# Transformer layers with grouped attention, feed-forward, mLSTM and pooled mixing

A Trainium2 kernel in raw Bass, and a series of changes to it. Each change is traced through the code, then its result is given.

The sync engine streams weight chunks into a ring of four `raw` slots. The Scalar engine copies each chunk to `w_hi`, the Vector engine forms the remainder `w_lo`, and TensorE multiplies with both parts, so a product with a weight chunk is summed from three matmuls. The chunk pipeline is ordered by `raw_ready`, `hi_ready`, `lo_ready` and `chunks_done`, with the splits running `AHEAD`, three chunks, in front of the matmuls. Each `splits` or `gemm` call walks its chunks in slots, and the normalisation, bias, attention and mLSTM steps are hung on chosen slots. Outputs gather in two PSUM sets that the Vector engine empties under `taken`, while the four `misc` banks `m[0]` to `m[3]` serve the side steps under semaphores of their own.

## The inputs

The reference program's inputs, by name, type and shape:

~~~text
x: float32 [1, 256, 2048]
rel_bias: float32 [32, 16]
mix_norm_g: float32 [1, 2048]
ffn_norm_g: float32 [1, 2048]
final_norm_g: float32 [2048]
nsa_w_in: float32 [1, 2048, 5168]
nsa_w_out: float32 [1, 2048, 2048]
cmp_pos_k: float32 [1, 32, 128]
cmp_w1_k: float32 [1, 4096, 256]
cmp_w2_k: float32 [1, 256, 128]
cmp_pos_v: float32 [1, 32, 128]
cmp_w1_v: float32 [1, 4096, 256]
cmp_w2_v: float32 [1, 256, 128]
s5_A_re: float32 [0, 128, 64]
s5_A_im: float32 [0, 128, 64]
s5_log_dt: float32 [0, 128]
s5_B_re: float32 [0, 128, 64, 16]
s5_B_im: float32 [0, 128, 64, 16]
s5_C_re: float32 [0, 128, 16, 64]
s5_C_im: float32 [0, 128, 16, 64]
s5_D: float32 [0, 2048]
s5_w_glu: float32 [0, 2048, 4096]
ffn_w_in: float32 [1, 2048, 11264]
ffn_w_out: float32 [1, 5632, 2048]
norm_pre_w_2: float32 [1, 2048]
w_in_2: float32 [1, 2048, 16400]
mlstm_i_bias_2: float32 [1, 8]
mlstm_f_bias_2: float32 [1, 8]
qk_conv_w_2: float32 [1, 4, 4096]
qk_conv_b_2: float32 [1, 4096]
mlstm_norm_w_2: float32 [1, 2048]
pool_w_2: float32 [1, 4, 256, 256]
pool_scale_2: float32 [1, 1024]
w_proj_mlstm_2: float32 [1, 2048, 2048]
w_proj_pool_2: float32 [1, 1024, 2048]
w_out_2: float32 [1, 2048, 2048]
norm_post_w_2: float32 [1, 2048]
~~~

## The kernel

This version passes the check below. Parts that the changes do not touch are left out, as marked.

~~~python
import math
from contextlib import ExitStack, contextmanager
import numpy as np
import concourse.bass as bass
from concourse import mybir
F32 = mybir.dt.float32
F32R = mybir.dt.float32r
ACT = mybir.ActivationFunctionType
ALU = mybir.AluOpType
P = 128
S = 256
D = 2048
TT = S // P
KT = D // P
HEADS, GROUPS, DH = 16, 4, 128
HPG = HEADS // GROUPS
CB, CS = 32, 16
NC = (S - CB) // CS + 1
BUCKETS, MAX_DIST = 32, 128
FF = 5632
FKT = FF // P
CH = 2 * DH
MH, MD = 8, 256
POOLS = (2, 4, 8, 16)
PG = 256
EPS = 1e-6
NEG = -1e30
BLK, FT = 512, 4
CC = 1024
NB = KT // 2
ND = FKT // 2
RING = 4
AHEAD = 3
NUP = FF // BLK
NML = 6 * NB
NMG = 3 * NB + NB // 2
C_KV = 0
C_G1 = C_KV + 6 * NB
C_CMP = C_G1 + 1
C_Q = C_CMP + 2 * NB
C_OUT = C_Q + 4 * NB
C_UP = C_OUT + 4 * NB
C_DOWN = C_UP + 2 * NUP * NB
C_ML = C_DOWN + 4 * ND
C_MG = C_ML + 1 + 4 * NML
C_WO = C_MG + 4 * NMG
CHUNKS = C_WO + 4 * NB
B_KV, B_G1, B_CMP, B_Q, B_OUT, B_UP = 0, 6, 7, 9, 13, 17
B_DOWN = B_UP + 2 * NUP
B_ML = B_DOWN + 4
B_MG = B_ML + 1 + 4 * 6
B_WO = B_MG + 4 * 4
TRI = P + S
O_SEL, O_CMP, O_WIN = 0, TRI, TRI + 32
PCOLS = O_WIN + TRI
Q_CONV, K_CONV, N_W, P_SC, P_W = 0, 20, 40, 44, 46
P_BAND = P_W + TT * PG
CUR = P_BAND + TT * S
MIX, FFN, FINAL, PRE, POST = range(5)
WARM_UP = 27
ATT_SLOTS = 12
ML_LINKS = 20
def real(gi, n):
    return n < HPG and (not isinstance(gi, int) or gi * HPG + n >= 0)
# ... lines 65 to 70 left out
    def at(self, j):
        return self.base + j if self.n == 0 else self.i * self.n + (self.base + j)
    def slot(self, j):
        return (self.base + j) % RING
    def lap(self, j):
        lap = (self.base + j) // RING
        return lap if self.n == 0 else self.i * (self.n // RING) + lap
    def exists(self, j):
        return self.n != 0 or self.base + j < CHUNKS
    def after_first_lap(self, j):
        return self.n != 0 or self.base + j >= RING
class Chain:
    def __init__(self, engine, done):
        self.engine, self.done, self.start, self.k, self.i, self.per = engine, done, 0, 0, 0, 0
# ... lines 85 to 90 left out
    def loop(self, start, end, per):
        self.start, self.k = self.start + self.k, 0
        with self.engine.Fori(start, end) as i:
            self.i, self.per = i, per
            self.start -= start * per
            yield i
            assert self.k == per, (self.k, per)
        self.start, self.k, self.i, self.per = self.start + end * per, 0, 0, 0
def program(nc, d):
    ctx = ExitStack()
    def sb(name, shape, dt=F32, scope=ctx):
        return scope.enter_context(nc.sbuf_tensor(name, shape, dt))
    def sem(name):
        return ctx.enter_context(nc.semaphore(name))
# ... lines 105 to 199 left out
    sets = [ctx.enter_context(nc.psum_tensor(f"set{n}", [P, 2 * BLK], F32)) for n in range(2)]
    m = [ctx.enter_context(nc.psum_tensor(f"misc{n}", [P, BLK], F32)) for n in range(4)]
    u_dram = nc.dram_tensor("u_dram", [HEADS, 2 * S], F32, kind="Internal").ap()
# ... lines 203 to 207 left out
    gains_in, small_in = sem("gains_in"), sem("small_in")
    consts, ones_ready = sem("consts"), sem("ones_ready")
    dve_own, act_own, pool_own = sem("dve_own"), sem("act_own"), sem("pool_own")
    xh_ready, x_ready = sem("xh_ready"), sem("x_ready")
    hg_ready = sem("hg_ready")
    stats_ready, stats_sum = sem("stats_ready"), sem("stats_sum")
    var_ready, rms_ready = sem("var_ready"), sem("rms_ready")
    rel_done, u_ready, u_out, bias_in = sem("rel_done"), sem("u_ready"), sem("u_out"), sem("bias_in")
    flip_done, bias_ready = sem("flip_done"), sem("bias_ready")
    gates_sig, gates_done, gates_ready = sem("gates_sig"), sem("gates_done"), sem("gates_ready")
    blk_in_ready, blk_h_ready, blk_ready = sem("blk_in_ready"), sem("blk_h_ready"), sem("blk_ready")
    hid_ready, hid_done, hid_copied, kvc_sum, kvc_ready = sem("hid_ready"), sem("hid_done"), sem("hid_copied"), sem("kvc_sum"), sem("kvc_ready")
    q_ready, vg_ready, bg_in = sem("q_ready"), sem("vg_ready"), sem("bg_in")
    scores_done, masked, exps_done = sem("scores_done"), sem("masked"), sem("exps_done")
    share_ready, probs_ready = sem("share_ready"), sem("probs_ready")
    pt_done, pt_ready, o_done, o_ready = sem("pt_done"), sem("pt_ready"), sem("o_done"), sem("o_ready")
    up_sig, up_prod, fh_ready, f_ready = sem("up_sig"), sem("up_prod"), sem("fh_ready"), sem("f_ready")
    cur_in, cur_free, decay_in = sem("cur_in"), sem("cur_free"), sem("decay_in")
    z_sig, pool_done, pool_ready, mix_done = sem("z_sig"), sem("pool_done"), sem("pool_ready"), sem("mix_done")
    yb_made, ybh_ready, yb_ready = sem("yb_made"), sem("ybh_ready"), sem("yb_ready")
    conv_ready, conv_sig, qkv_ready = sem("conv_ready"), sem("conv_sig"), sem("qkv_ready")
    gt_done, g2_pre, g2_log, g2_f, f_done, g_ready, g_row_done, g_row_ready, g_bc_done, decay_arg, decay_ready = (
        sem("gt_done"), sem("g2_pre"), sem("g2_log"), sem("g2_f"), sem("f_done"), sem("g_ready"), sem("g_row_done"),
        sem("g_row_ready"), sem("g_bc_done"), sem("decay_arg"), sem("decay_ready"))
    ms_done, mp_ready, mpt_done, mpt_ready = sem("ms_done"), sem("mp_ready"), sem("mpt_done"), sem("mpt_ready")
# ... lines 233 to 241 left out
    def row(n):
        return rms[:, n, 0:S]
    def rows(n, count=FT):
        return row(n).unsqueeze(1).to_broadcast([P, count, S])
    def col(n, t):
        return rms[:, n, S + t:S + t + 1]
    def flat(ap):
        return ap.rearrange("p a b -> p (a b)")
    block = ctx.enter_context(nc.Block())
    def ml_block(i, b):
        if isinstance(i, int) and i == 0 and b == 0:
            return Pos(C_ML), B_ML
        number = B_ML + 1 + b
        return Pos(C_ML + 1 + b * NB, i, NML), (number + 6 * i if isinstance(i, int) else i * 6 + number)
    def ml_set(i, b):
        return (B_ML + (0 if isinstance(i, int) and i == 0 and b == 0 else 1) + b) % 2
    @block.sync
    def _(sp):
        def load(c, slot):
            sp.dma_start(raw[slot][:, :], d["weights"][c]).then_inc(raw_ready[slot], 16)
        def load_x(n):
            sp.dma_start(h[:, 4 * n:4 * n + 4, :],
                         d["x"][4 * n:4 * n + 4].rearrange("k p s -> p k s")).then_inc(x_in[n], 16)
        load(0, 0)
        load_x(0)
        load_x(1)
        load(1, 1)
        load_x(2)
        load(2, 2)
        load_x(3)
        load(3, 3)
        with sp.Fori(1, CHUNKS // RING) as i:
            for n in range(RING):
                sp.wait_ge(lo_ready, i * RING + (n - RING + 1))
                load(i * RING + n, n)
        for c in range(CHUNKS // RING * RING, CHUNKS):
            sp.wait_ge(lo_ready, c - RING + 1)
            load(c, c % RING)
        for n, ready, count in ((0, y_ready, 1), (1, y_ready, 2), (2, y2_ready, 1), (3, y_ready, 3)):
            sp.wait_ge(ready, count)
            sp.dma_start(d["out"][4 * n:4 * n + 4].rearrange("k p s -> p k s"),
                         y_t[:, 4 * n:4 * n + 4, :]).then_inc(y_out, 16)
        sp.wait_ge(y_out, 64)
    @block.gpsimd
    def _(pool):
        own = Chain(pool, pool_own)
        g = nc.gpsimd
        pool.dma_start(gains[:, :, :], d["gains"]).then_inc(gains_in, 16)
        for dst, name in ((rel[0:BUCKETS, :], "rel"), (ohd[:, :], "ohd"),
                          (w2[:, :, :, :], "w2"), (pos[:, :, :], "pos"), (valid[:, :], "valid")):
# ... lines 292 to 299 left out
        def squares(src, k, first):
# ... lines 301 to 304 left out
            else:
                own.link(g.tensor_tensor(sq[:, 0, :], sq[:, 0, :], sq[:, 1, :], ALU.add))
                last = g.tensor_tensor(stat[:, k, :], stat[:, k, :], sq[:, 0, :], ALU.add)
            last.then_inc(stats_ready, 1)
        for n in range(4):
            pool.wait_ge(x_in[n], 16)
            if n:
                pool.wait_ge(stats_ready, n)
            squares(h[:, 4 * n:4 * n + 4, :], 0, n == 0)
        pool.wait_ge(u_ready, 1)
# ... lines 315 to 323 left out
        def load_bias(gi):
            pool.dma_start(bias_g[:, :, :], bias[:, bass.ds(gi * HPG, HPG), :]).then_inc(bg_in, 16)
        def group(gi, first=False, last_group=False):
            for n in range(HPG):
                if n == 1:
                    if not first:
                        pool.wait_ge(o_done, gi * HPG)
                    for b in range(2):
                        g.tensor_copy(v_g[:, b, :, :], v_sw[:, b, :, bass.ds(gi * DH, DH)])
                    g.tensor_copy(v_cg[:, :], v_c[:, gi, :]).then_inc(vg_ready, 1)
                if n == HPG - 1 and not last_group:
                    pool.wait_ge(masked, gi * HPG + HPG)
# ... lines 336 to 353 left out
        with own.loop(1, 4, 3) as n:
            pool.wait_ge(taken, n + (B_OUT + 1))
            pool.wait_ge(stats_ready, n + 4)
            squares(h[:, bass.ds(n * 4, 4), :], 0, False)
        pool.wait_ge(rms_ready, 2)
        pool.wait_ge(hg_ready, 1)
        squares(h[:, 0:4, :], 0, True)
        pool.wait_ge(stats_ready, 9)
        squares(f_a[:, :, :], 1, True)
        with own.loop(1, 4, 6) as n:
            pool.wait_ge(hg_ready, n + 1)
            pool.wait_ge(stats_ready, n * 2 + 8)
            squares(h[:, bass.ds(n * 4, 4), :], 0, False)
            pool.wait_ge(stats_ready, n * 2 + 9)
            squares(f_a[:, :, :], 1, False)
        pool.wait_ge(chunks_done, C_ML)
# ... lines 370 to 374 left out
        with pool.Fori(1, 4) as i:
            pool.wait_ge(cur_free, i)
            g.tensor_copy(dec[:, :, :], decay[:, bass.ds(i * 2, 2), :]).then_inc(dec_ready, 1)
            pool.dma_start(cur[:, :], d["cur"][i]).then_inc(cur_in, 16)
        pool.wait_ge(taken, B_WO + 1)
        pool.wait_ge(rms_ready, 4)
        squares(out_t[:, 0:4, :], 0, True)
        with own.loop(1, 3, 3) as n:
            pool.wait_ge(taken, n + (B_WO + 1))
            pool.wait_ge(stats_ready, n + 16)
            squares(out_t[:, bass.ds(n * 4, 4), :], 0, False)
        pool.wait_ge(rms_ready, 5)
        pool.wait_ge(y_scaled, 3)
        part = y_t[:, 2 * FT:3 * FT, :]
        own.link(g.tensor_tensor(part, part, rows(POST), ALU.mult))
        g.tensor_tensor(part, part, h[:, 2 * FT:3 * FT, :], ALU.add).then_inc(y2_ready, 1)
    @block.scalar
    def _(act):
        own = Chain(act, act_own)
        a = nc.scalar.activation
        def split(at, j):
            if not at.exists(j):
                return
            act.wait_ge(raw_ready[at.slot(j)], (at.lap(j) + 1) * 16)
            if at.after_first_lap(j):
                act.wait_ge(chunks_done, at.at(j) - (RING - 1))
            a(w_hi[at.slot(j)][:, :], raw[at.slot(j)][:, :], ACT.Copy).then_inc(hi_ready, 1)
        def splits(at, count, extras=None):
            for j in range(count):
                split(at, j + AHEAD)
                if extras and j in extras:
                    extras[j]()
        def operand(kt, n, first):
            gain = gain2[:, kt] if n is None else gains[:, n, kt]
            a(x_hi[:, kt, :], h[:, kt, :], ACT.Copy, scale=gain).then_inc(xh_ready, 1)
        def root(n, count):
            act.wait_ge(var_ready, count)
            a(rms[:, n, :], rtmp[:, :], ACT.Sqrt).then_inc(rms_ready, 1)
        start = Pos(C_KV)
        act.wait_ge(gains_in, 16)
        split(start, 0)
        for n in range(4):
            act.wait_ge(x_in[n], 16)
            for kt in range(4 * n, 4 * n + 4):
                operand(bass.ds(kt, 1), MIX, True)
                if kt % 4 == 1 and n + 1 < AHEAD:
                    split(start, n + 1)
        def take_bias(half):
            act.wait_ge(flip_done, half + 1)
            for n in range(4):
                head = half * 8 + 2 * n
                last = a(bias[:, head:head + 2, 0:S], m[n][:, :].rearrange("p (a s) -> p a s", a=2), ACT.Copy)
            last.then_inc(bias_ready, 1)
        splits(Pos(C_KV), NB, {6: lambda: root(MIX, 1)})
        splits(Pos(C_KV + NB), NB, {2: lambda: take_bias(0), 5: lambda: take_bias(1)})
        for n in range(2):
            def blk_high(n=n):
                act.wait_ge(blk_in_ready, 2 * n + 2)
                a(blk_hi[:, n, :, :].rearrange("p l c -> p (l c)"),
                  blk_in[:, :, :, :].rearrange("p l g c -> p (l g c)"), ACT.Copy).then_inc(blk_h_ready, 1)
            splits(Pos(C_KV + 2 * NB, n, NB), NB, {2: blk_high})
        for n in range(2):
            splits(Pos(C_KV + 4 * NB, n, NB), NB)
        def gate_sigmoid():
            act.wait_ge(taken, B_G1 + 1)
            a(g_sig[:, :], g_sig[:, :], ACT.Sigmoid).then_inc(gates_sig, 1)
        splits(Pos(C_G1), 1)
# ... lines 442 to 454 left out
        def take_pt(gi, n):
# ... lines 456 to 460 left out
            a(prob_t[:, 1, :], m[3][:, 0:TRI], ACT.Copy)
            a(prob_ct[:, P:S], m[3][0:NC, TRI:BLK], ACT.Copy).then_inc(pt_ready, 1)
        def attention(gi, slot):
            n = slot // 2
# ... lines 465 to 469 left out
        def attentions(gi, slots=NB):
            return {s: lambda s=s: attention(gi, s) for s in range(slots)}
# ... lines 472 to 475 left out
        def out_operand(n):
            for f in range(FT):
                act.wait_ge(taken, n + (B_OUT + 1))
                operand(bass.ds(n * FT + f, 1), FFN, False)
# ... lines 480 to 484 left out
        def up(i, first):
# ... lines 486 to 489 left out
            act.wait_ge(up_prod, i + 1)
            a(f_hi[:, bass.ds(i * FT, FT), :], f_b[:, :, :], ACT.Copy).then_inc(fh_ready, 1)
        up(0, True)
        with act.Fori(1, NUP) as i:
            up(i, False)
        with act.Fori(0, 2) as i:
            for b in range(2):
                splits(Pos(C_DOWN + b * ND, i, 2 * ND), ND)
                act.wait_ge(taken, i * 2 + (B_DOWN + b + 1))
                for f in range(FT):
                    operand(bass.ds(i * (2 * FT) + (b * FT + f), 1), None, False)
        def zg_sigmoid(i):
            act.wait_ge(taken, i * 6 + (B_ML + 7))
            a(t2[:, :, :], t1[:, :, :], ACT.Sigmoid).then_inc(zg_sig, 1)
        def ya_high(i):
            act.wait_ge(ya_made, i + 1)
            a(ya_hi[:, bass.ds(i * FT, FT), :], hn, ACT.Copy).then_inc(yah_ready, 1)
        def mlstm(i, first):
            splits(ml_block(i, 0)[0], NB, {6: lambda: root(FINAL, 3)} if first else
                   {0: lambda: zg_sigmoid(i - 1), 2: lambda: ya_high(i - 1)})
            if first:
                root(PRE, 4)
            act.wait_ge(taken, ml_block(i, 0)[1] + 1)
            a(t2[:, 0:2, :], t1[:, 2:4, :], ACT.Sigmoid).then_inc(z_sig, 1)
            if first:
                splits(Pos(C_ML + NB), 1)
            def softplus():
                act.wait_ge(g2_pre, 1)
                own.link(a(g_t[:, 1, :, :], g_t[:, 0, :, :], ACT.Exp))
                a(g_t[:, 1, :, :], g_t[:, 1, :, :], ACT.Ln, bias=1.0).then_inc(g2_log, 1)
            def yb_high():
                act.wait_ge(yb_made, i + 1)
                a(yb_hi[:, bass.ds(i * 2, 2), :], t2[:, 2:4, :], ACT.Copy).then_inc(ybh_ready, 1)
            def conv_sigmoid(n):
                act.wait_ge(conv_ready, i * 2 + (n + 1))
                a(t2[:, :, :], t1[:, :, :], ACT.Sigmoid).then_inc(conv_sig, 1)
            def decays(pair):
                act.wait_ge(decay_arg, 1)
                for k in (2 * pair, 2 * pair + 1):
                    for t in range(TT):
                        part = decay[:, k, t * P:(t + 1) * P + t * P]
                        last = a(part, part, ACT.Exp, bias=g_max[:, k, t:t + 1])
                if pair == MH // 2 - 1:
                    last = a(emm[:, :, :], emm[:, :, :], ACT.Exp)
                last.then_inc(decay_ready, 1)
            splits(ml_block(i, 1)[0], NB, {5: yb_high} | ({2: softplus} if first else {}))
            splits(ml_block(i, 2)[0], NB, {4: lambda: conv_sigmoid(0)})
            decay_steps = {k: lambda k=k: decays(k) for k in range(MH // 2)} if first else {}
            splits(ml_block(i, 3)[0], NB, {4: lambda: conv_sigmoid(1)} | decay_steps)
            def take_pmt(n):
                act.wait_ge(mpt_done, i * 2 + (n + 1))
                a(pm_t[:, :], m[1][:, 0:TRI], ACT.Copy).then_inc(mpt_ready, 1)
            def square(n):
                act.wait_ge(mh_ready, i * 2 + (n + 1))
                a(t2[:, 2 * n:2 * n + 2, :], hn[:, 2 * n:2 * n + 2, :], ACT.Square).then_inc(mh_sq, 1)
            def head_root(n):
                act.wait_ge(mn_var, i * 2 + (n + 1))
                a(t1[:, 2 + n, :], t1[:, n, :], ACT.Sqrt).then_inc(mn_root, 1)
            splits(ml_block(i, 4)[0], NB, {4: lambda: take_pmt(0), 6: lambda: square(0)})
            act.wait_ge(taken, ml_block(i, 4)[1] + 1)
            a(oz[:, :, :], t1[:, :, :], ACT.Sigmoid).then_inc(o_sig, 1)
            splits(ml_block(i, 5)[0], NB, {0: lambda: take_pmt(1), 3: lambda: square(1), 4: lambda: head_root(0),
                                           6: lambda: head_root(1)})
        mlstm(0, True)
        with act.Fori(1, 4) as i:
            mlstm(i, False)
        zg_sigmoid(3)
        ya_high(3)
        with act.Fori(0, 4) as i:
            splits(Pos(C_MG, i, NMG), NB)
            act.wait_ge(taken, i * 4 + (B_MG + 1))
            a(m_a[:, :, :], m_a[:, :, :], ACT.Sigmoid).then_inc(ga_sig, 1)
            splits(Pos(C_MG + NB, i, NMG), NB)
            act.wait_ge(taken, i * 4 + (B_MG + 2))
            a(m_b[:, :, :], m_b[:, :, :], ACT.Sigmoid).then_inc(gb_sig, 1)
            splits(Pos(C_MG + 2 * NB, i, NMG), NB)
            splits(Pos(C_MG + 3 * NB, i, NMG), NB // 2)
            act.wait_ge(mg_made, i + 1)
            a(m_hi[:, bass.ds(i * FT, FT), :], m_t[:, :, :], ACT.Copy).then_inc(mh2_ready, 1)
        def scale_y(n):
            act.wait_ge(taken, B_WO + n + 1)
            for kt in range(n * FT, (n + 1) * FT):
                last = a(y_t[:, kt, :], out_t[:, kt, :], ACT.Copy, scale=gains[:, POST, kt:kt + 1])
            last.then_inc(y_scaled, 1)
        for n in range(4):
            splits(Pos(C_WO + n * NB), NB, {2: lambda n=n: scale_y(n - 1)} if n else None)
        act.wait_ge(stats_ready, 19)
        for k in range(2):
            act.wait_ge(taken, B_WO + 4 + k)
            a(sq[:, 2 * k:2 * k + 2, :], out_t[:, 3 * FT + 2 * k:3 * FT + 2 * k + 2, :], ACT.Square).then_inc(out_sq, 1)
        root(POST, 5)
        scale_y(3)
    @block.vector
    def _(dve):
        own = Chain(dve, dve_own)
        v = nc.vector
        tt, stt = v.tensor_tensor, v.scalar_tensor_tensor
        def split(at, j):
            if not at.exists(j):
                return
            dve.wait_ge(hi_ready, at.at(j) + 1)
            s = at.slot(j)
            tt(w_lo[s][:, :], raw[s][:, :], w_hi[s][:, :].bitcast(F32), ALU.subtract).then_inc(lo_ready, 1)
        def splits(at, count, extras=None, urgent=None):
            for j in range(count):
                if urgent and j in urgent:
                    urgent[j]()
                split(at, j + AHEAD)
                if extras and j in extras:
                    extras[j]()
            dve.wait_ge(chunks_done, at.at(count))
        def psum(number):
            return sets[number % 2][:, :].rearrange("p (f s) -> p f s", f=FT)
        def operand(kt, n, count):
            gain = gain2[:, kt] if n is None else gains[:, n, kt]
            dve.wait_ge(xh_ready, count)
            stt(x_lo[:, kt, :], h[:, kt, :], gain, x_hi[:, kt, :].bitcast(F32),
                ALU.mult, ALU.subtract).then_inc(x_ready, 1)
        def variance(count, bank=0, width=S + TT):
            dve.wait_ge(stats_sum, count)
            own.link(v.tensor_scalar(rtmp[:, 0:width], m[bank][:, 0:width], 1.0 / D, EPS, ALU.mult, ALU.add))
            v.reciprocal(rtmp[:, 0:width], rtmp[:, 0:width]).then_inc(var_ready, 1)
        v.memset(ones[:, :], 1.0).then_inc(ones_ready, 1)
        start = Pos(C_KV)
# ... lines 614 to 616 left out
        for n in range(4):
            for kt in range(4 * n, 4 * n + 4):
                operand(bass.ds(kt, 1), MIX, kt + 1)
                if kt % 4 == 1 and n + 1 < AHEAD:
                    split(start, n + 1)
        def take(number, dst, norm, scale=None):
            if scale is None:
                tt(dst, psum(number), rows(norm), ALU.mult).then_inc(taken, 1)
            else:
                stt(dst, psum(number), scale, rows(norm), ALU.mult, ALU.mult).then_inc(taken, 1)
        def take_tokens(number, dsts, norm, width=BLK):
            for t in range(TT):
                last = v.tensor_scalar(dsts[t], sets[number % 2][:, t * width:t * width + dsts[t].shape[-1]],
                                       col(norm, t), None, ALU.mult)
            last.then_inc(taken, 1)
        def relative():
            dve.wait_ge(rel_done, 1)
            v.tensor_copy(u_row[:, :], m[3][0:HEADS, :]).then_inc(u_ready, 1)
        splits(Pos(C_KV), NB, {2: relative, 5: lambda: variance(1)})
        dve.wait_ge(rms_ready, 1)
        dve.wait_ge(u_out, 16)
        take(B_KV, kv_c[:, 0, :, :], MIX)
        splits(Pos(C_KV + NB), NB)
        take(B_KV + 1, kv_c[:, 1, :, :], MIX)
        for n in range(2):
            def blk_input(n=n):
                dve.wait_ge(taken, B_KV + n + 1)
                if n == 0:
                    dve.wait_ge(small_in, 80)
                for half in range(2):
                    src = kv_c[:, n, :, :].rearrange("p g (c l) -> p l g c", l=CS)[:, :, :, half:half + NC]
# ... lines 648 to 661 left out
        splits(Pos(C_G1), 1)
        tt(g_sig[:, :], sets[B_G1 % 2][0:3 * HEADS, 0:S], rms[0:3 * HEADS, MIX, 0:S], ALU.mult).then_inc(taken, 1)
        def gates_out():
            dve.wait_ge(gates_done, 1)
# ... lines 666 to 674 left out
        def hidden():
            dve.wait_ge(hid_done, 1)
            v.tensor_copy(hid[:, :, :, :].rearrange("p n f c -> p (n f c)"),
                          m[2][:, 0:4 * GROUPS * NC]).then_inc(hid_copied, 1)
        def compressed():
            dve.wait_ge(kvc_sum, 1)
            v.tensor_copy(k_c[:, :, :].rearrange("p g c -> p (g c)"), m[0][:, 0:GROUPS * NC])
            v.tensor_copy(v_c[:, :, :].rearrange("p g d -> p (g d)"), m[1][0:NC, :]).then_inc(kvc_ready, 1)
        def mask_scores(gi, n):
            head = gi * HPG + n
            if n == 0:
                dve.wait_ge(bg_in, gi * 16 + 16)
            dve.wait_ge(scores_done, head + 1)
            if not (isinstance(gi, int) and gi * HPG + n < 2):
# ... lines 689 to 720 left out
        def heads_out(gi, slots=NB):
            return {2 * n: lambda n=n: take_head(gi, n - 3) for n in range((slots + 1) // 2) if real(gi, n - 3)}
# ... lines 723 to 727 left out
        def softmaxes(gi, slots=NB):
            return {2 * n + 1: lambda n=n: softmax_step(gi, n) for n in range(slots // 2)}
# ... lines 730 to 743 left out
        def first_out():
            dve.wait_ge(chunks_done, C_OUT + 14)
            out_block(B_OUT, 0)
# ... lines 747 to 756 left out
            def gated():
                dve.wait_ge(up_sig, i + 1)
                own.link(tt(f_a[:, :, :], f_a[:, :, :], f_b[:, :, :], ALU.mult))
# ... lines 760 to 769 left out
        def down(i, b):
# ... lines 771 to 773 left out
            dve.wait_ge(taken, i * 2 + (B_DOWN + b + 1))
            dve.wait_ge(stats_ready, i * 4 + (8 + 2 * b))
            for f in range(FT):
                kt = bass.ds(i * (2 * FT) + (b * FT + f), 1)
# ... lines 778 to 782 left out
        with dve.Fori(0, 2) as i:
            down(i, 0)
            down(i, 1)
        def second_variance():
            dve.wait_ge(rms_ready, 3)
            own.link(tt(rtmp[:, :], rms[:, FINAL, :], rms[:, FINAL, :], ALU.mult))
            own.link(tt(rtmp[:, :], rtmp[:, :], m[1][:, 0:S + TT], ALU.mult))
            own.link(v.tensor_scalar(rtmp[:, :], rtmp[:, :], 1.0 / D, EPS, ALU.mult, ALU.add))
            v.reciprocal(rtmp[:, :], rtmp[:, :]).then_inc(var_ready, 1)
        def zg_times_z(i):
            dve.wait_ge(taken, i * 6 + (B_ML + 7))
            own.link(tt(hn, hn, t1[:, :, :], ALU.mult))
        def zg_times_sigmoid(i):
            dve.wait_ge(zg_sig, i + 1)
            tt(hn, hn, t2[:, :, :], ALU.mult).then_inc(ya_made, 1)
        def ya_low(i):
            dve.wait_ge(yah_ready, i + 1)
            kts = bass.ds(i * FT, FT)
            tt(ya_lo[:, kts, :], hn, ya_hi[:, kts, :].bitcast(F32), ALU.subtract).then_inc(ya_ready, 1)
        def mlstm(i, first):
            at, number = ml_block(i, 0)
            the_set = ml_set(i, 0)
            splits(at, NB, {5: lambda: variance(4), 7: second_variance} if first else
                   {0: lambda: zg_times_z(i - 1), 1: lambda: zg_times_sigmoid(i - 1), 3: lambda: ya_low(i - 1)})
            if first:
                dve.wait_ge(rms_ready, 4)
                own.link(tt(rms[:, PRE, :], rms[:, PRE, :], rms[:, FINAL, :], ALU.mult))
            for t in range(TT):
                v.tensor_scalar(t1[:, t, :], sets[the_set][:, t * PG:(t + 1) * PG], col(PRE, t), None, ALU.mult)
            tt(t1[:, 2:4, :], sets[the_set][:, BLK:].rearrange("p (f s) -> p f s", f=2), rows(PRE, 2),
               ALU.mult).then_inc(taken, 1)
            if first:
                splits(Pos(C_ML + NB), 1)
                tt(g_fm[:, :], sets[(B_ML + 1) % 2][0:2 * MH, 0:S], rms[0:2 * MH, PRE, 0:S], ALU.mult).then_inc(taken, 1)
            def z_silu():
                dve.wait_ge(z_sig, i + 1)
                own.link(tt(t1[:, 2:4, :], t1[:, 2:4, :], t2[:, 0:2, :], ALU.mult))
# ... lines 820 to 826 left out
            def log_forget():
                dve.wait_ge(g2_log, 1)
                stt(g_t[:, 0, :, :], g_pre[:, :, MH:2 * MH], 0.0, g_t[:, 1, :, :], ALU.min, ALU.subtract).then_inc(g2_f, 1)
# ... lines 830 to 834 left out
            def row_copy():
                dve.wait_ge(g_row_done, 1)
                v.tensor_copy(g_row, m[2][0:MH, 0:S]).then_inc(g_row_ready, 1)
# ... lines 838 to 853 left out
            def take_pooled():
                dve.wait_ge(pool_done, i + 1)
                v.tensor_copy(flat(t2[:, 0:2, :]), m[0][:, :]).then_inc(pool_ready, 1)
# ... lines 857 to 867 left out
            def take_conv_input(b):
                tt(cq[:, :, 3:S + 3], sets[ml_set(i, b)][:, :].rearrange("p (f s) -> p f s", f=FT), rows(PRE),
                   ALU.mult).then_inc(taken, 1)
            def convolve(b, params, k):
                if k == 0:
                    dve.wait_ge(taken, ml_block(i, b)[1] + 1)
                for f in range(FT):
                    c = params + 5 * f
# ... lines 876 to 883 left out
                else:
                    last.then_inc(conv_ready, 1)
            def silu(dst, b, scale):
                dve.wait_ge(conv_ready, i * 2 + (b + 1))
                dve.wait_ge(conv_sig, i * 2 + (b + 1))
                stt(dst, t1[:, :, :], scale, t2[:, :, :], ALU.mult, ALU.mult).then_inc(qkv_ready, 1)
            def together(*steps):
                return lambda: [step() for step in steps]
            if first:
# ... lines 893 to 930 left out
            def head_out(n):
                dve.wait_ge(mh_done, i * 2 + (n + 1))
                v.tensor_copy(hn[:, 2 * n:2 * n + 2, :], m[2][:, :].rearrange("p (a s) -> p a s", a=2)).then_inc(mh_ready, 1)
            def head_sum(n):
                dve.wait_ge(mh_sq, i * 2 + (n + 1))
                tt(t2[:, 2 * n, :], t2[:, 2 * n, :], t2[:, 2 * n + 1, :], ALU.add).then_inc(mh_sum, 1)
# ... lines 937 to 951 left out
            def gate_out():
                dve.wait_ge(cur_free, i + 1)
                dve.wait_ge(o_sig, i + 1)
                own.link(tt(hn, hn, oz[:, :, :], ALU.mult))
            splits(ml_block(i, 4)[0], NB, {2: lambda: head_probs(0), 5: lambda: head_out(0), 6: lambda: head_probs(1)})
            tt(t1[:, :, :], sets[ml_set(i, 4)][:, :].rearrange("p (f s) -> p f s", f=FT), rows(PRE), ALU.mult).then_inc(taken, 1)
            splits(ml_block(i, 5)[0], NB,
                   {0: lambda: head_sum(0), 2: lambda: head_out(1), 3: lambda: head_var(0), 4: lambda: head_sum(1),
                    5: lambda: head_norm(0), 6: lambda: head_var(1), 7: together(lambda: head_norm(1), gate_out)})
            tt(t1[:, :, :], sets[ml_set(i, 5)][:, :].rearrange("p (f s) -> p f s", f=FT), rows(PRE), ALU.mult).then_inc(taken, 1)
        v.memset(cq[:, :, 0:3], 0.0)
        mlstm(0, True)
        with own.loop(1, 4, ML_LINKS) as i:
            mlstm(i, False)
        zg_times_z(3)
        zg_times_sigmoid(3)
        ya_low(3)
        with dve.Fori(0, 4) as i:
            splits(Pos(C_MG, i, NMG), NB)
            take(B_MG, m_a[:, :, :], PRE)
            splits(Pos(C_MG + NB, i, NMG), NB)
            take(B_MG + 1, m_b[:, :, :], PRE)
            splits(Pos(C_MG + 2 * NB, i, NMG), NB)
            dve.wait_ge(ga_sig, i + 1)
            tt(m_a[:, :, :], psum(B_MG + 2), m_a[:, :, :], ALU.mult).then_inc(taken, 1)
            splits(Pos(C_MG + 3 * NB, i, NMG), NB // 2)
            dve.wait_ge(gb_sig, i + 1)
            tt(m_b[:, :, :], psum(B_MG + 3), m_b[:, :, :], ALU.mult).then_inc(taken, 1)
            dve.wait_ge(taken, i * 4 + (B_MG + 4))
            tt(m_t[:, :, :], m_a[:, :, :], m_b[:, :, :], ALU.add).then_inc(mg_made, 1)
            dve.wait_ge(mh2_ready, i + 1)
            kts = bass.ds(i * FT, FT)
            tt(m_lo[:, kts, :], m_t[:, :, :], m_hi[:, kts, :].bitcast(F32), ALU.subtract).then_inc(m_ready, 1)
        def out_taken(n):
            if n < 3:
                v.tensor_copy(out_t[:, n * FT:(n + 1) * FT, :], psum(B_WO + n)).then_inc(taken, 1)
            else:
                for k in range(2):
                    v.tensor_copy(out_t[:, n * FT + 2 * k:n * FT + 2 * k + 2, :],
                                  psum(B_WO + n)[:, 2 * k:2 * k + 2, :]).then_inc(taken, 1)
        def first_layer_out(kt):
            stt(h[:, kt, :], h[:, kt, :], gains[:, FINAL, kt:kt + 1], row(FINAL), ALU.mult, ALU.mult)
        for n in range(4):
            splits(Pos(C_WO + n * NB), NB, {j: lambda kt=n * FT + j: first_layer_out(kt) for j in range(FT)})
            out_taken(n)
        variance(5, width=S)
        dve.wait_ge(rms_ready, 5)
        for n in (0, 1, 3):
            dve.wait_ge(y_scaled, n + 1)
            part = y_t[:, n * FT:(n + 1) * FT, :]
            own.link(tt(part, part, rows(POST), ALU.mult))
            tt(part, part, h[:, n * FT:(n + 1) * FT, :], ALU.add).then_inc(y_ready, 1)
    @block.tensor
    def _(pe):
# ... lines 1006 to 1012 left out
        def features(at, j, out, hi, lo, kts, first, ft=FT, ft0=0, last_in_bank=None):
            slot = at.slot(j)
            for k, kt in enumerate(kts):
                for f in range(ft):
                    c = k * BLK + (ft0 + f) * P
                    o = out[:, (ft0 + f) * S:(ft0 + f + 1) * S]
                    starts = first and k == 0 and f % 2 == 0
                    mm(o, w_hi[slot][:, c:c + P], hi[:, kt, :], start=starts, stop=False, skip_group_check=True)
                    mm(o, w_hi[slot][:, c:c + P], lo[:, kt, :], start=False, stop=False, skip_group_check=True)
                    last = mm(o, w_lo[slot][:, c:c + P], hi[:, kt, :], start=False, stop=True, skip_group_check=True)
            return last
        def tokens(at, j, out, hi, lo, kts, first, width, cols=0, per_k=BLK, pitch=BLK):
            slot = at.slot(j)
            for k, kt in enumerate(kts):
                for t in range(TT):
                    o = out[:, t * pitch:t * pitch + width]
                    c = k * per_k + cols
                    x = slice(t * P, (t + 1) * P)
                    starts = first and k == 0 and (t == 0 or pitch == BLK)
                    mm(o, hi[:, kt, x], w_hi[slot][:, c:c + width], start=starts, stop=False, skip_group_check=True)
                    mm(o, hi[:, kt, x], w_lo[slot][:, c:c + width], start=False, stop=False, skip_group_check=True)
                    last = mm(o, lo[:, kt, x], w_hi[slot][:, c:c + width], start=False, stop=True, skip_group_check=True)
            return last
        def chunk(at, j, wait, emit):
            pe.wait_ge(lo_ready, at.at(j) + 1)
            if wait:
                pe.wait_ge(*wait)
            emit().then_inc(chunks_done, 1)
        def gemm(at, number, the_set, n=NB, ready=None, hi=x_hi, lo=x_lo, same=False, tokenwise=False, steps=None):
            await_set(number, same)
            out = sets[the_set]
            for j in range(n):
                kts = (2 * j, 2 * j + 1)
                wait = ready(kts[1]) if ready else None
                if tokenwise:
                    chunk(at, j, wait, lambda: tokens(at, j, out, hi, lo, kts, j == 0, BLK))
                else:
                    chunk(at, j, wait, lambda: features(at, j, out, hi, lo, kts, j == 0))
                if steps and j in steps:
                    steps[j]()
# ... lines 1053 to 1061 left out
        def operand_ready(count):
            return lambda kt: (x_ready, count + kt + 1)
        pe.wait_ge(ones_ready, 1)
        for _ in range(WARM_UP):
            mm(m[3][:, 0:P], ones[:, :], ones[:, :], start=True, stop=True)
        def relative():
            pe.wait_ge(small_in, 80)
            pe.wait_ge(consts, 1)
            mm(m[3][0:HEADS, :], rel[:, :], ohd[:, :], start=True, stop=True).then_inc(rel_done, 1)
        def stats(k, bank, count):
            pe.wait_ge(stats_ready, count)
            mm(m[bank][:, 0:S], ones[:, :], stat[:, k, :], start=True, stop=True)
            for t in range(TT):
                last = mm(m[bank][:, S + t:S + t + 1], stat[:, k, t * P:(t + 1) * P], ones[:, 0:1], start=True, stop=True)
            last.then_inc(stats_sum, 1)
        def flip_bias(half):
            pe.wait_ge(consts, 2)
            pe.wait_ge(bias_in, 16)
            pe.wait_ge(u_ready, 1)
            if half:
                pe.wait_ge(bias_ready, 1)
            for n in range(4):
                head = half * 8 + 2 * n
                last = mm(m[n][:, :], flip[:, :], bias[:, head:head + 2, 0:S], start=True, stop=True)
            last.then_inc(flip_done, 1)
        steps = {0: {1: relative, 5: lambda: stats(0, 0, 4)}, 1: {1: lambda: flip_bias(0), 4: lambda: flip_bias(1)}}
        for n in range(4):
            gemm(Pos(C_KV + n * NB), B_KV + n, n % 2, ready=operand_ready(0) if n == 0 else None, steps=steps.get(n))
        for n in range(4, 6):
            gemm(Pos(C_KV + n * NB), B_KV + n, n % 2, tokenwise=True)
        await_set(B_G1)
        narrow(Pos(C_G1), sets[B_G1 % 2], 3 * HEADS)
        def gates():
            pe.wait_ge(gates_sig, 1)
            for t in range(TT):
                last = nc.tensor.transpose(m[0][:, t * 48:(t + 1) * 48], g_sig[:, t * P:(t + 1) * P],
                                           ident[0:3 * HEADS, 0:3 * HEADS])
            last.then_inc(gates_done, 1)
# ... lines 1100 to 1157 left out
        def values(gi, n):
            if n == 0:
                pe.wait_ge(vg_ready, gi + 1)
            pe.wait_ge(pt_ready, gi * HPG + (n + 1))
            if n + 2 < HPG:
# ... lines 1163 to 1179 left out
        def attentions(gi, slots=NB):
            return {s: lambda s=s: attention(gi, s) for s in range(slots)}
# ... lines 1182 to 1185 left out
        def heads_ready(kt):
            return (o_ready, kt + 1)
# ... lines 1188 to 1206 left out
        with pe.Fori(1, NUP) as i:
            up(i, False)
        with pe.Fori(0, 2) as i:
            for b in range(2):
                gemm(Pos(C_DOWN + b * ND, i, 2 * ND), i * 2 + (B_DOWN + b), (B_DOWN + b) % 2, n=ND,
                     hi=f_hi, lo=f_lo, ready=(lambda kt: (f_ready, kt // FT + 1)) if b == 0 else None)
        def mlstm(i, first):
            at, number = ml_block(i, 0)
            out = sets[ml_set(i, 0)]
            await_set(number)
            for j in range(NB):
                kts = (2 * j, 2 * j + 1)
                def pool_chunk():
                    tokens(at, j, out, x_hi, x_lo, kts, j == 0, PG, pitch=PG)
                    return features(at, j, out, x_hi, x_lo, kts, j == 0, ft=2, ft0=2)
                chunk(at, j, (x_ready, 2 * KT + kts[1] + 1) if first else None, pool_chunk)
                if first and j == 4:
                    stats(0, 0, 16)
                    stats(1, 1, 16)
            if first:
                await_set(B_ML + 1)
                narrow(Pos(C_ML + NB), sets[(B_ML + 1) % 2], 2 * MH)
            def gate_inputs():
                pe.wait_ge(taken, B_ML + 2)
                for t in range(TT):
                    last = nc.tensor.transpose(m[3][:, t * 2 * MH:(t + 1) * 2 * MH], g_fm[:, t * P:(t + 1) * P],
                                               ident[0:2 * MH, 0:2 * MH])
                last.then_inc(gt_done, 1)
            def pooled():
# ... lines 1236 to 1294 left out
            def head_values(n):
                pe.wait_ge(mpt_ready, i * 2 + (n + 1))
                if n == 0:
                    pe.wait_ge(taken, ml_block(i, 3)[1] + 1)
                if not (first and n == 0):
                    pe.wait_ge(mh_ready, i * 2 + n)
# ... lines 1301 to 1325 left out
        with pe.Fori(0, 2) as i:
            for b in range(2):
                gemm(Pos(C_WO + b * NB, i, 2 * NB), i * 2 + (B_WO + b), (B_WO + b) % 2, hi=m_hi, lo=m_lo,
                     ready=(lambda kt: (m_ready, kt // FT + 1)) if b == 0 else None)
        pe.wait_ge(stats_ready, 19)
        mm(m[0][:, 0:S], ones[:, :], stat[:, 0, :], start=True, stop=False)
        for f in range(FT):
            pe.wait_ge(out_sq, f // 2 + 1)
            last = mm(m[0][:, 0:S], ones[:, :], sq[:, f, :], start=False, stop=f == FT - 1)
        last.then_inc(stats_sum, 1)
# ... lines 1336 to 1367 left out
def blocks(w):
    k, n = w.shape
    return w.reshape(k // (2 * P), 2, P, n // BLK, BLK).transpose(3, 0, 2, 1, 4).reshape(n // BLK, k // (2 * P), P, CC)
def lay_out(a):
    def vec(x):
        return x.reshape(-1, P).T
# ... lines 1374 to 1378 left out
    def gate_chunk(w):
        out = np.zeros((1, P, CC), np.float32)
        out[0, :, :KT * w.shape[1]] = w.reshape(KT, P, w.shape[1]).transpose(1, 0, 2).reshape(P, -1)
        return out
# ... lines 1383 to 1433 left out
def kernel(**inputs):
# ... lines 1435 to 1438 left out
    d = {k[3:]: nc.dram_tensor(k, v.shape, mybir.dt.from_np(v.dtype), kind="ExternalInput").ap() for k, v in arrays.items()}
    d["out"] = nc.dram_tensor("out", (KT, P, S), F32, kind="ExternalOutput").ap()
# ... lines 1441 to 1444 left out
~~~

## The check

Each version is built for the chip and then run in the instruction-level simulator with its race detector on. The run must end, and the outputs must be finite and agree with the reference within bounds. A version can fail by a data race (a PSUM bank conflict among them), a semaphore race, a deadlock, NaN or inf, wrong values, a read of memory that it has not written, or a refusal by the build. The simulator fills memory that was never written with NaN and refuses most reads of bytes that still belong to an earlier tile.

## Change 1, to the kernel above

~~~diff
--- before.py
+++ after.py
@@ -417,8 +417,8 @@
             act.wait_ge(x_in[n], 16)
             for kt in range(4 * n, 4 * n + 4):
                 operand(bass.ds(kt, 1), MIX, True)
-                if kt % 4 == 1 and n + 1 < AHEAD:
-                    split(start, n + 1)
+                if kt % 4 == 1 and n < AHEAD:
+                    split(start, n)
         def take_bias(half):
             act.wait_ge(flip_done, half + 1)
             for n in range(4):
@@ -548,8 +548,8 @@
             splits(ml_block(i, 4)[0], NB, {4: lambda: take_pmt(0), 6: lambda: square(0)})
             act.wait_ge(taken, ml_block(i, 4)[1] + 1)
             a(oz[:, :, :], t1[:, :, :], ACT.Sigmoid).then_inc(o_sig, 1)
-            splits(ml_block(i, 5)[0], NB, {0: lambda: take_pmt(1), 3: lambda: square(1), 4: lambda: head_root(0),
-                                           6: lambda: head_root(1)})
+            splits(ml_block(i, 5)[0], NB, {0: lambda: take_pmt(1), 2: lambda: square(1), 3: lambda: head_root(0),
+                                           5: lambda: head_root(1)})
         mlstm(0, True)
         with act.Fori(1, 4) as i:
             mlstm(i, False)
@@ -566,19 +566,10 @@
             splits(Pos(C_MG + 3 * NB, i, NMG), NB // 2)
             act.wait_ge(mg_made, i + 1)
             a(m_hi[:, bass.ds(i * FT, FT), :], m_t[:, :, :], ACT.Copy).then_inc(mh2_ready, 1)
-        def scale_y(n):
-            act.wait_ge(taken, B_WO + n + 1)
-            for kt in range(n * FT, (n + 1) * FT):
-                last = a(y_t[:, kt, :], out_t[:, kt, :], ACT.Copy, scale=gains[:, POST, kt:kt + 1])
-            last.then_inc(y_scaled, 1)
-        for n in range(4):
-            splits(Pos(C_WO + n * NB), NB, {2: lambda n=n: scale_y(n - 1)} if n else None)
-        act.wait_ge(stats_ready, 19)
-        for k in range(2):
-            act.wait_ge(taken, B_WO + 4 + k)
-            a(sq[:, 2 * k:2 * k + 2, :], out_t[:, 3 * FT + 2 * k:3 * FT + 2 * k + 2, :], ACT.Square).then_inc(out_sq, 1)
+        with act.Fori(0, 3) as i:
+            splits(Pos(C_WO, i, NB), NB)
+        splits(Pos(C_WO, 3, NB), NB)
         root(POST, 5)
-        scale_y(3)
     @block.vector
     def _(dve):
         own = Chain(dve, dve_own)
~~~

The change makes the scalar engine's opening loop call `split(start, n)`, moves `square(1)`, `head_root(0)` and `head_root(1)` one slot earlier, and replaces its closing `scale_y` and `out_sq` work with plain `splits` calls. Two things are to be checked: whether each `hi_ready` count still stands for the `w_hi` chunk its waiters assume, and whether every remaining wait on `y_scaled` and `out_sq` has an increment.

`split(start, 0)` still stands before the Scalar loop. At `n == 0`, after the operand of `kt` 1, the new line splits chunk 0 again; chunks 1 and 2 follow at `n` 1 and 2. Each split adds 1 to `hi_ready`, so counts 1 and 2 both stand for `w_hi[0]`. `w_hi[1]` is first written at count 3, after `x_in[1]` and the operands of `kt` 2 to 5.

The Vector loop is unchanged. After its operand of `kt` 1 it calls `split(start, 1)`, which waits for `hi_ready` 2 and subtracts `w_hi[1]`. That count is in while four operand copies still stand ahead of the first write of `w_hi[1]`, so the subtraction reads memory that nothing has written.

`scale_y` and the `out_sq` loop held the increments, and the waits remain: `pe.wait_ge(out_sq, f // 2 + 1)`, and `y_scaled` 1, 2 and 4 on Vector and 3 on GpSimd. These waits without increments would block the end of the program; the read at chunk 1 is met first.

Verdict: it reads memory that it has not written, or goes out of bounds.

Result: the version read memory that it had not written, or went out of bounds.

~~~text
RuntimeError: Attempt to read data for sbuf tensor w_hi1 (id: 11) accessed memory that's uninitialized
~~~

## Change 2, to the kernel above

~~~diff
--- before.py
+++ after.py
@@ -217,7 +217,7 @@
     gates_sig, gates_done, gates_ready = sem("gates_sig"), sem("gates_done"), sem("gates_ready")
     blk_in_ready, blk_h_ready, blk_ready = sem("blk_in_ready"), sem("blk_h_ready"), sem("blk_ready")
     hid_ready, hid_done, hid_copied, kvc_sum, kvc_ready = sem("hid_ready"), sem("hid_done"), sem("hid_copied"), sem("kvc_sum"), sem("kvc_ready")
-    q_ready, vg_ready, bg_in = sem("q_ready"), sem("vg_ready"), sem("bg_in")
+    vg_ready, bg_in = sem("vg_ready"), sem("bg_in")
     scores_done, masked, exps_done = sem("scores_done"), sem("masked"), sem("exps_done")
     share_ready, probs_ready = sem("share_ready"), sem("probs_ready")
     pt_done, pt_ready, o_done, o_ready = sem("pt_done"), sem("pt_ready"), sem("o_done"), sem("o_ready")
@@ -425,8 +425,8 @@
                 head = half * 8 + 2 * n
                 last = a(bias[:, head:head + 2, 0:S], m[n][:, :].rearrange("p (a s) -> p a s", a=2), ACT.Copy)
             last.then_inc(bias_ready, 1)
-        splits(Pos(C_KV), NB, {6: lambda: root(MIX, 1)})
-        splits(Pos(C_KV + NB), NB, {2: lambda: take_bias(0), 5: lambda: take_bias(1)})
+        splits(Pos(C_KV), NB, {7: lambda: root(MIX, 1)})
+        splits(Pos(C_KV + NB), NB, {3: lambda: take_bias(0), 6: lambda: take_bias(1)})
         for n in range(2):
             def blk_high(n=n):
                 act.wait_ge(blk_in_ready, 2 * n + 2)
@@ -553,10 +553,8 @@
         mlstm(0, True)
         with act.Fori(1, 4) as i:
             mlstm(i, False)
-        zg_sigmoid(3)
-        ya_high(3)
-        with act.Fori(0, 4) as i:
-            splits(Pos(C_MG, i, NMG), NB)
+        def merge(i, extras=None):
+            splits(Pos(C_MG, i, NMG), NB, extras)
             act.wait_ge(taken, i * 4 + (B_MG + 1))
             a(m_a[:, :, :], m_a[:, :, :], ACT.Sigmoid).then_inc(ga_sig, 1)
             splits(Pos(C_MG + NB, i, NMG), NB)
@@ -566,6 +564,9 @@
             splits(Pos(C_MG + 3 * NB, i, NMG), NB // 2)
             act.wait_ge(mg_made, i + 1)
             a(m_hi[:, bass.ds(i * FT, FT), :], m_t[:, :, :], ACT.Copy).then_inc(mh2_ready, 1)
+        merge(0, {0: lambda: zg_sigmoid(3), 2: lambda: ya_high(3)})
+        with act.Fori(1, 4) as i:
+            merge(i)
         def scale_y(n):
             act.wait_ge(taken, B_WO + n + 1)
             for kt in range(n * FT, (n + 1) * FT):
@@ -632,7 +633,7 @@
         def relative():
             dve.wait_ge(rel_done, 1)
             v.tensor_copy(u_row[:, :], m[3][0:HEADS, :]).then_inc(u_ready, 1)
-        splits(Pos(C_KV), NB, {2: relative, 5: lambda: variance(1)})
+        splits(Pos(C_KV), NB, {2: relative, 7: lambda: variance(1)})
         dve.wait_ge(rms_ready, 1)
         dve.wait_ge(u_out, 16)
         take(B_KV, kv_c[:, 0, :, :], MIX)
@@ -802,7 +803,7 @@
         def mlstm(i, first):
             at, number = ml_block(i, 0)
             the_set = ml_set(i, 0)
-            splits(at, NB, {5: lambda: variance(4), 7: second_variance} if first else
+            splits(at, NB, {6: lambda: variance(4), 7: second_variance} if first else
                    {0: lambda: zg_times_z(i - 1), 1: lambda: zg_times_sigmoid(i - 1), 3: lambda: ya_low(i - 1)})
             if first:
                 dve.wait_ge(rms_ready, 4)
@@ -963,11 +964,8 @@
         mlstm(0, True)
         with own.loop(1, 4, ML_LINKS) as i:
             mlstm(i, False)
-        zg_times_z(3)
-        zg_times_sigmoid(3)
-        ya_low(3)
-        with dve.Fori(0, 4) as i:
-            splits(Pos(C_MG, i, NMG), NB)
+        def merge(i, extras=None):
+            splits(Pos(C_MG, i, NMG), NB, extras)
             take(B_MG, m_a[:, :, :], PRE)
             splits(Pos(C_MG + NB, i, NMG), NB)
             take(B_MG + 1, m_b[:, :, :], PRE)
@@ -982,6 +980,9 @@
             dve.wait_ge(mh2_ready, i + 1)
             kts = bass.ds(i * FT, FT)
             tt(m_lo[:, kts, :], m_t[:, :, :], m_hi[:, kts, :].bitcast(F32), ALU.subtract).then_inc(m_ready, 1)
+        merge(0, {0: lambda: zg_times_z(3), 1: lambda: zg_times_sigmoid(3), 3: lambda: ya_low(3)})
+        with dve.Fori(1, 4) as i:
+            merge(i)
         def out_taken(n):
             if n < 3:
                 v.tensor_copy(out_t[:, n * FT:(n + 1) * FT, :], psum(B_WO + n)).then_inc(taken, 1)
@@ -1078,13 +1079,14 @@
             pe.wait_ge(consts, 2)
             pe.wait_ge(bias_in, 16)
             pe.wait_ge(u_ready, 1)
+            pe.wait_ge(var_ready, 1)
             if half:
                 pe.wait_ge(bias_ready, 1)
             for n in range(4):
                 head = half * 8 + 2 * n
                 last = mm(m[n][:, :], flip[:, :], bias[:, head:head + 2, 0:S], start=True, stop=True)
             last.then_inc(flip_done, 1)
-        steps = {0: {1: relative, 5: lambda: stats(0, 0, 4)}, 1: {1: lambda: flip_bias(0), 4: lambda: flip_bias(1)}}
+        steps = {0: {1: relative, 6: lambda: stats(0, 0, 4)}, 1: {2: lambda: flip_bias(0), 5: lambda: flip_bias(1)}}
         for n in range(4):
             gemm(Pos(C_KV + n * NB), B_KV + n, n % 2, ready=operand_ready(0) if n == 0 else None, steps=steps.get(n))
         for n in range(4, 6):
@@ -1220,7 +1222,7 @@
                     tokens(at, j, out, x_hi, x_lo, kts, j == 0, PG, pitch=PG)
                     return features(at, j, out, x_hi, x_lo, kts, j == 0, ft=2, ft0=2)
                 chunk(at, j, (x_ready, 2 * KT + kts[1] + 1) if first else None, pool_chunk)
-                if first and j == 4:
+                if first and j == 5:
                     stats(0, 0, 16)
                     stats(1, 1, 16)
             if first:
~~~

The change drops `q_ready`, shifts several statistics and bias steps to later slots, adds a `var_ready` wait in `flip_bias`, and folds the last `zg` and `ya` steps into `merge(0)`. Two things are to be checked: whether `variance(1)` finishes reading `m[0]` before `flip_bias(0)` overwrites it, and whether the engines can reach the `zg_sig`, `ya_made` and `yah_ready` increments awaited inside `merge(0)`.

`variance(1)` stands in Vector slot 7 of the first `splits`, behind the split of chunk 10. Its `tensor_scalar` reads `m[0]` into `rtmp`; the linked `reciprocal` works on `rtmp` and raises `var_ready` to 1. `flip_bias(0)` follows chunk 10, whose `lo_ready` 11 comes from a split ahead of `variance(1)`. The added `pe.wait_ge(var_ready, 1)` is what orders them: the Trainium skill's PSUM page calls the Vector queue strict FIFO and has increments fire on completion. It can be met, since `stats` runs after chunk 6 and the Scalar split of chunk 10 waits for `chunks_done` 7 and for a load that follows `lo_ready` 7.

In `merge(0)` a slot's split precedes its extra. `zg_sigmoid(3)`, Scalar slot 0, waits for `taken` `B_ML + 25`, which Vector's `mlstm(3)` ends on, and gives `zg_sig` 4. Vector slot 1 gives `ya_made` 4, Scalar slot 2 gives `yah_ready` 4, and Vector slot 3 consumes it. The splits up to there wait for at most `chunks_done` `C_MG + 3`, and those three chunks were already split in `mlstm(3)`.

Verdict: it passes the check.

Result: the version passed the check.

## Change 3, on top of change 2

~~~diff
--- before.py
+++ after.py
@@ -217,7 +217,7 @@
     gates_sig, gates_done, gates_ready = sem("gates_sig"), sem("gates_done"), sem("gates_ready")
     blk_in_ready, blk_h_ready, blk_ready = sem("blk_in_ready"), sem("blk_h_ready"), sem("blk_ready")
     hid_ready, hid_done, hid_copied, kvc_sum, kvc_ready = sem("hid_ready"), sem("hid_done"), sem("hid_copied"), sem("kvc_sum"), sem("kvc_ready")
-    vg_ready, bg_in = sem("vg_ready"), sem("bg_in")
+    q_ready, vg_ready, bg_in = sem("q_ready"), sem("vg_ready"), sem("bg_in")
     scores_done, masked, exps_done = sem("scores_done"), sem("masked"), sem("exps_done")
     share_ready, probs_ready = sem("share_ready"), sem("probs_ready")
     pt_done, pt_ready, o_done, o_ready = sem("pt_done"), sem("pt_ready"), sem("o_done"), sem("o_ready")
@@ -426,7 +426,7 @@
                 last = a(bias[:, head:head + 2, 0:S], m[n][:, :].rearrange("p (a s) -> p a s", a=2), ACT.Copy)
             last.then_inc(bias_ready, 1)
         splits(Pos(C_KV), NB, {7: lambda: root(MIX, 1)})
-        splits(Pos(C_KV + NB), NB, {3: lambda: take_bias(0), 6: lambda: take_bias(1)})
+        splits(Pos(C_KV + NB), NB, {2: lambda: take_bias(0), 5: lambda: take_bias(1)})
         for n in range(2):
             def blk_high(n=n):
                 act.wait_ge(blk_in_ready, 2 * n + 2)
@@ -1086,7 +1086,7 @@
                 head = half * 8 + 2 * n
                 last = mm(m[n][:, :], flip[:, :], bias[:, head:head + 2, 0:S], start=True, stop=True)
             last.then_inc(flip_done, 1)
-        steps = {0: {1: relative, 6: lambda: stats(0, 0, 4)}, 1: {2: lambda: flip_bias(0), 5: lambda: flip_bias(1)}}
+        steps = {0: {1: relative, 6: lambda: stats(0, 0, 4)}, 1: {1: lambda: flip_bias(0), 4: lambda: flip_bias(1)}}
         for n in range(4):
             gemm(Pos(C_KV + n * NB), B_KV + n, n % 2, ready=operand_ready(0) if n == 0 else None, steps=steps.get(n))
         for n in range(4, 6):
~~~

The change declares `q_ready` again and moves both `flip_bias` steps and both `take_bias` steps one slot earlier, leaving `variance(1)` in slot 7. Two things are to be checked: whether the `var_ready` wait keeps `flip_bias(0)` from writing `m[0]` before `variance(1)` has read it, and whether the waits on `flip_done` and `bias_ready` can be met from the new slots without a cycle through `chunks_done`.

`variance(1)` stays in Vector slot 7 of the first `splits`, while `flip_bias(0)` now follows chunk 9. Chunk 9 waits for `lo_ready` 10, given by the split in slot 6, ahead of `variance(1)`. The order comes from `pe.wait_ge(var_ready, 1)`: the first count is the `reciprocal` of `variance(1)`, which works on the `rtmp` that the linked `tensor_scalar` made from `m[0]`. TensorE holding there blocks nothing it needs. The Vector split of chunk 10 needs `hi_ready` 11, its Scalar split needs `chunks_done` 7, and `stats` after chunk 6 has given `stats_sum` 1.

`take_bias(0)`, Scalar slot 2, follows the split of chunk 13, which waits for `chunks_done` 10, the end of chunk 9. `flip_done` 1 then comes from `flip_bias(0)`. `flip_bias(1)` follows chunk 12, split in slot 1 on both engines, and its `bias_ready` 1 comes from Scalar slot 2. `take_bias(1)`, slot 5, follows the split of chunk 16, which waits for `chunks_done` 13, the end of chunk 12, and then takes `flip_done` 2. Each wait points to earlier work, so no cycle forms.

Verdict: it passes the check.

Result: the version passed the check.

## Change 4, on top of change 3

~~~diff
--- before.py
+++ after.py
@@ -425,7 +425,7 @@
                 head = half * 8 + 2 * n
                 last = a(bias[:, head:head + 2, 0:S], m[n][:, :].rearrange("p (a s) -> p a s", a=2), ACT.Copy)
             last.then_inc(bias_ready, 1)
-        splits(Pos(C_KV), NB, {7: lambda: root(MIX, 1)})
+        splits(Pos(C_KV), NB, {6: lambda: root(MIX, 1)})
         splits(Pos(C_KV + NB), NB, {2: lambda: take_bias(0), 5: lambda: take_bias(1)})
         for n in range(2):
             def blk_high(n=n):
@@ -633,7 +633,7 @@
         def relative():
             dve.wait_ge(rel_done, 1)
             v.tensor_copy(u_row[:, :], m[3][0:HEADS, :]).then_inc(u_ready, 1)
-        splits(Pos(C_KV), NB, {2: relative, 7: lambda: variance(1)})
+        splits(Pos(C_KV), NB, {2: relative, 5: lambda: variance(1)})
         dve.wait_ge(rms_ready, 1)
         dve.wait_ge(u_out, 16)
         take(B_KV, kv_c[:, 0, :, :], MIX)
@@ -803,7 +803,7 @@
         def mlstm(i, first):
             at, number = ml_block(i, 0)
             the_set = ml_set(i, 0)
-            splits(at, NB, {6: lambda: variance(4), 7: second_variance} if first else
+            splits(at, NB, {5: lambda: variance(4), 7: second_variance} if first else
                    {0: lambda: zg_times_z(i - 1), 1: lambda: zg_times_sigmoid(i - 1), 3: lambda: ya_low(i - 1)})
             if first:
                 dve.wait_ge(rms_ready, 4)
@@ -1079,14 +1079,13 @@
             pe.wait_ge(consts, 2)
             pe.wait_ge(bias_in, 16)
             pe.wait_ge(u_ready, 1)
-            pe.wait_ge(var_ready, 1)
             if half:
                 pe.wait_ge(bias_ready, 1)
             for n in range(4):
                 head = half * 8 + 2 * n
                 last = mm(m[n][:, :], flip[:, :], bias[:, head:head + 2, 0:S], start=True, stop=True)
             last.then_inc(flip_done, 1)
-        steps = {0: {1: relative, 6: lambda: stats(0, 0, 4)}, 1: {1: lambda: flip_bias(0), 4: lambda: flip_bias(1)}}
+        steps = {0: {1: relative, 5: lambda: stats(0, 0, 4)}, 1: {1: lambda: flip_bias(0), 4: lambda: flip_bias(1)}}
         for n in range(4):
             gemm(Pos(C_KV + n * NB), B_KV + n, n % 2, ready=operand_ready(0) if n == 0 else None, steps=steps.get(n))
         for n in range(4, 6):
@@ -1222,7 +1221,7 @@
                     tokens(at, j, out, x_hi, x_lo, kts, j == 0, PG, pitch=PG)
                     return features(at, j, out, x_hi, x_lo, kts, j == 0, ft=2, ft0=2)
                 chunk(at, j, (x_ready, 2 * KT + kts[1] + 1) if first else None, pool_chunk)
-                if first and j == 5:
+                if first and j == 4:
                     stats(0, 0, 16)
                     stats(1, 1, 16)
             if first:
~~~

The change moves the `stats`, `variance` and `root(MIX, 1)` steps to earlier slots and removes the `var_ready` wait from `flip_bias`. Two things are to be checked: whether the `lo_ready` wait ahead of `flip_bias(0)` implies that `variance(1)` has read `m[0]`, and whether `variance(4)`, `root(FINAL, 3)` and `second_variance` can each reach the `stats_sum`, `var_ready` and `rms_ready` counts they need.

`flip_bias(0)` follows chunk 9, and `chunk` holds chunk 9 for `lo_ready` 10. The Vector engine gives that count with the split of chunk 9 in slot 6 of the first `splits`. `variance(1)` is now the extra of slot 5, so its read of `m[0]` and its `reciprocal` are both ahead of that split. The PSUM page of the Trainium skill makes the Vector queue strict FIFO and ties an increment to its instruction's completion, so `lo_ready` 10 implies that `m[0]` has been read. `variance(1)` itself waits for `stats` after chunk 5, which of the Vector splits needs no more than `lo_ready` 6, given in slot 2.

In `mlstm(0)` both `stats` calls follow chunk 4, with the same two increments of `stats_sum`. `variance(4)`, Vector slot 5, sits behind the split of chunk 8, whose Scalar split waits for chunk 4, and gives `var_ready` 3. `root(FINAL, 3)`, Scalar slot 6, takes it and gives `rms_ready` 3. `second_variance`, Vector slot 7, follows the split of chunk 10, which Scalar makes after that root; its wait is met, and `m[1]` was covered by `stats_sum` 4.

Verdict: it passes the check.

Result: the version passed the check.
